# A change to a kernel

A Trainium2 kernel in Tile. Each change is traced through the code before it is run; then its result is given, and at the end why.

## The inputs

From the reference program:

~~~python
D_MODEL = 1024
BATCH = 1
SEQ = 512
DEPTH = 2
HG_HEADS = 4
HG_DIM = 64
HG_WIDTH = HG_HEADS * HG_DIM
HG_CHUNK = 64
ATT_HEADS = 4
ATT_DIM = 64
ATT_WIDTH = ATT_HEADS * ATT_DIM
IDX_HEADS = 8
IDX_DIM = 64
TOPK_MAX = 256
Q_BLOCK = 128
ROPE_THETA = 10000.0
SSM_HEADS = 8
SSM_HEADDIM = 64
SSM_WIDTH = SSM_HEADS * SSM_HEADDIM
SSM_GROUPS = 2
SSM_STATE = 128
SSM_CONV = 4
SSM_CHUNK = 128
CONV_CH = SSM_WIDTH + 2 * SSM_GROUPS * SSM_STATE
MIX_WIDTH = HG_WIDTH + ATT_WIDTH + SSM_WIDTH
IN_SPLITS = (HG_WIDTH, HG_WIDTH, HG_WIDTH, HG_WIDTH,
             ATT_WIDTH, ATT_DIM, ATT_DIM, IDX_HEADS * IDX_DIM, IDX_DIM, IDX_HEADS,
             SSM_WIDTH, CONV_CH, SSM_HEADS)
IN_WIDTH = (4 * HG_WIDTH + ATT_WIDTH + 2 * ATT_DIM + IDX_HEADS * IDX_DIM + IDX_DIM + IDX_HEADS
            + SSM_WIDTH + CONV_CH + SSM_HEADS)
D_FF = 2816
EPS = 1e-6
NEG_BIG = -1e30
kernel_name = "hybrid_hgrn2_dsa_ssd_macaron_adaln"
_drawn_inputs = setup_inputs
def setup_inputs(seed: int = 0) -> dict:
    key = jax.random.key(seed)
    ks = jax.random.split(key, 24)
    f32 = jnp.float32
    def nrm(k, shape, s):
        return jax.random.normal(k, shape, f32) * s
    x = nrm(ks[0], (BATCH, SEQ, D_MODEL), 1.0)
    c = nrm(ks[1], (BATCH, D_MODEL), 1.0)
    w_ada = nrm(ks[2], (DEPTH, D_MODEL, 9 * D_MODEL), 0.5 * D_MODEL ** -0.5)
    b_ada = nrm(ks[3], (DEPTH, 9 * D_MODEL), 0.02)
    norm_g = 1.0 + nrm(ks[4], (DEPTH, 3, D_MODEL), 0.05)
    w_ffn_gu = nrm(ks[5], (DEPTH, 2, D_MODEL, 2 * D_FF), D_MODEL ** -0.5)
    w_ffn_down = nrm(ks[6], (DEPTH, 2, D_FF, D_MODEL), D_FF ** -0.5)
    w_in = nrm(ks[7], (DEPTH, D_MODEL, IN_WIDTH), D_MODEL ** -0.5)
    w_out = nrm(ks[8], (DEPTH, MIX_WIDTH, D_MODEL), MIX_WIDTH ** -0.5)
    lb_logits = nrm(ks[9], (DEPTH, HG_WIDTH), 1.0)
    hg_norm_g = 1.0 + nrm(ks[10], (DEPTH, HG_WIDTH), 0.05)
    idx_k_norm_g = 1.0 + nrm(ks[11], (DEPTH, IDX_DIM), 0.05)
    idx_k_norm_b = nrm(ks[12], (DEPTH, IDX_DIM), 0.01)
    conv_w = nrm(ks[13], (DEPTH, SSM_CONV, CONV_CH), SSM_CONV ** -0.5)
    conv_b = nrm(ks[14], (DEPTH, CONV_CH), 0.01)
    dt0 = jnp.exp(jax.random.uniform(ks[15], (DEPTH, SSM_HEADS), f32, math.log(1e-3), math.log(1e-1)))
    dt_bias = dt0 + jnp.log(-jnp.expm1(-dt0))
    a_log = jnp.log(jax.random.uniform(ks[16], (DEPTH, SSM_HEADS), f32, 1.0, 16.0))
    d_skip = 1.0 + nrm(ks[17], (DEPTH, SSM_HEADS), 0.1)
    ssm_norm_g = 1.0 + nrm(ks[18], (DEPTH, SSM_WIDTH), 0.05)
    final_norm_g = 1.0 + nrm(ks[19], (D_MODEL,), 0.05)
    return {"x": x, "c": c, "w_ada": w_ada, "b_ada": b_ada, "norm_g": norm_g,
            "w_ffn_gu": w_ffn_gu, "w_ffn_down": w_ffn_down, "w_in": w_in, "w_out": w_out,
            "lb_logits": lb_logits, "hg_norm_g": hg_norm_g, "idx_k_norm_g": idx_k_norm_g,
            "idx_k_norm_b": idx_k_norm_b, "conv_w": conv_w, "conv_b": conv_b, "dt_bias": dt_bias,
            "a_log": a_log, "d_skip": d_skip, "ssm_norm_g": ssm_norm_g, "final_norm_g": final_norm_g}
def setup_inputs(seed=0):
    import zlib
    import numpy as np
    out = dict(_drawn_inputs(seed))
    spreads = {}
    factors = {'hg_norm_g': 7.421,
     'idx_k_norm_g': 8.0,
     'idx_k_norm_b': 8.0,
     'conv_b': 8.0,
     'd_skip': 3.173,
     'ssm_norm_g': 3.647}
    for name, (base, spread) in spreads.items():
        noise = np.random.default_rng([zlib.crc32(name.encode()), seed]).standard_normal(out[name].shape)
        drawn = base * np.exp(spread * noise) if base else spread * noise
        out[name] = __import__('jax').numpy.asarray(drawn.astype(out[name].dtype))
    for name, factor in factors.items():
        out[name] = (out[name] * factor).astype(out[name].dtype)
    return out
~~~

## The kernel

This version passes the check below. Parts that the changes do not touch are left out, as marked.

~~~python
import math
from contextlib import ExitStack
import numpy as np
import concourse.bacc as bacc
import concourse.bass as bass
import concourse.tile as tile
from concourse import mybir
from concourse.bass_utils import run_bass_kernel_spmd
F32 = mybir.dt.float32
F32R = mybir.dt.float32r
U8 = mybir.dt.uint8
AF = mybir.ActivationFunctionType
OP = mybir.AluOpType
AX = mybir.AxisListType
P = 128
D = 1024
S = 512
NF = D // P
NB = S // P
DEPTH = 2
DFF = 2816
NJ = DFF // P
EPS = 1e-6
NEG = -1e30
GONE = -3e38
TOPK = 128
IH = 8
AH = 4
SH = 8
WAHEAD = 3000
SEQ = "xwxwxwxxxxx"
WE = (1, 0, 0, 1)
KR = (3, 4)
NA = 8
SPACE = 1.0
LEVLAT = 11.0
ATTLAT = 9.0
IDXLAT = 3.6
HP = 500
ORD = 'thas'
DORD = 'hiqvc'
HOLD = 2.5
FP = (2,)
KT = (7, 10)
KO = (2, 3, 4, 5, 6, 7)
SLOTS = {"H": 16, "A": 14, "B": 19, "C": 18}
WBUF = 3
GF = (6, 7, 10, 11, 12, 13, 14, 15, 16, 17)
NU = 18
DSPLIT = ((0, 6), (6, 11))
LEVELS = (64, 32, 16, 8, 4, 2, 1)
C_UP, C_LOW, C_NEG, C_COSF, C_SINF, C_COST, C_SINT, C_END = 0, 128, 256, 384, 896, 1408, 1536, 1664
V_BADA, V_NG, V_HGG, V_SSG, V_CW, V_CB, V_DS, V_END = 0, 72, 96, 98, 102, 134, 142, 146
R_KG, R_KB, R_DTB, R_ALOG, R_END = 0, 64, 128, 136, 144
def body(nc, tc, A):
    ctx = ExitStack()
    with ctx:
        pool = lambda name, bufs, **kw: ctx.enter_context(tc.tile_pool(name=name, bufs=bufs, **kw))
        cp = pool("consts", 1)
        wp = pool("weights", 4)
        ap = pool("acts", 1)
        sp = pool("small", 2)
        pm = pool("psmm", 2, space=bass.MemoryType.PSUM)
        pq = pool("pssm", 2, space=bass.MemoryType.PSUM)
        V, ACT, PE, GP = nc.vector, nc.scalar, nc.tensor, nc.gpsimd
        def act(tag, name, dt=F32, shape=(P, S)):
            return ap.tile(list(shape), dt, name=name, tag="act" + tag, bufs=SLOTS[tag])
        def mm(name, shape=(P, S)):
            return pm.tile(list(shape), F32, name=name, tag="mm")
        def sm(name, shape=(P, S)):
            return pq.tile(list(shape), F32, name=name, tag="sm", bufs=2)
        def pair(name):
            return pq.tile([P, 2, S], F32, name=name, tag="pair", bufs=2)
        def blk(b):
            return slice(b * P, (b + 1) * P)
        with tc.high_priority(0):
            ident = cp.tile([P, P], F32, name="ident")
            nc.sync.dma_start(ident, A["ident"])
            cT = cp.tile([P, NF], F32, name="cT")
            nc.sync.dma_start(cT, A["cT"])
            vec = [cp.tile([P, V_END], F32, name=f"vec{l}") for l in range(DEPTH)]
            nc.sync.dma_start(vec[0], A["vecs"][0])
            X = []
            for f in range(NF):
                t = cp.tile([P, S], F32, name=f"x{f}")
                nc.sync.dma_start(t, A["xT"][:, f, :])
                X.append(t)
        cst = cp.tile([P, C_END], F32, name="cst")
# ... lines 89 to 95 left out
        fng = cp.tile([P, NF], F32, name="fng")
        masks = cp.tile([P, len(LEVELS), NB * 64], U8, name="masks")
        lbl = cp.tile([P, DEPTH, 2], F32, name="lbl")
        rows = [cp.tile([P, R_END], F32, name=f"rows{l}") for l in range(DEPTH)]
        def late_constants():
            nc.sync.dma_start(cst, A["cst"])
            nc.sync.dma_start(vec[1], A["vecs"][1])
            nc.sync.dma_start(fng, A["fng"])
            nc.sync.dma_start(lbl, A["lbl"])
            for l in range(DEPTH):
                nc.sync.dma_start(rows[l], A["rows"][l])
        ones = cp.tile([P, P], F32, name="ones")
        V.memset(ones, 1.0)
        mhalf = cp.tile([P, 16], F32, name="mhalf")
        V.memset(mhalf, -0.5)
        cond = cp.tile([P, NF], F32, name="cond")
        with tc.high_priority(0):
            ACT.activation(cond, cT, AF.Silu)
            crow = cp.tile([P, 2, S], F32, name="crow")
            for h in range(2):
                ps = mm("crowp")
                for k in range(4):
                    PE.transpose(ps[:, blk(k)], cond[:, 4 * h + k:4 * h + k + 1].to_broadcast([P, P]), ident)
                ACT.activation(crow[:, h], ps, AF.Copy)
        lbs = cp.tile([P, DEPTH, 2, 2], F32, name="lbs")
        def lower_bounds():
            w = cp.tile([P, 4, 2], F32, name="lbw")
            e0, e1, t0 = w[:, 0], w[:, 1], w[:, 2]
            V.tensor_tensor(t0, lbl[:, 0], lbl[:, 1], op=OP.max)
            V.tensor_tensor(e0, lbl[:, 0], t0, op=OP.subtract)
            V.tensor_tensor(e1, lbl[:, 1], t0, op=OP.subtract)
            ACT.activation(w[:, 0:2], w[:, 0:2], AF.Exp)
            V.tensor_add(t0, e0, e1)
            V.reciprocal(t0, t0)
            V.tensor_mul(e0, e0, t0)
            V.tensor_mul(e1, e1, t0)
            V.tensor_sub(lbs[:, 0, 0], e0, e0)
            V.tensor_add(t0, e0, e1)
            V.tensor_sub(lbs[:, 1, 0], t0, e0)
            for l in range(DEPTH):
                V.tensor_scalar(lbs[:, l, 1], lbs[:, l, 0], -1.0, 1.0, op0=OP.mult, op1=OP.add)
        mod = [cp.tile([P, NU, 4], F32, name=f"mod{l}") for l in range(DEPTH)]
        gsc = [cp.tile([P, 3, NF], F32, name=f"gsc{l}") for l in range(DEPTH)]
        gate_of = lambda l, i, f: mod[l][:, i * 6 + 4 + f // 4, f % 4:f % 4 + 1]
        shift_of = lambda l, i, f: mod[l][:, i * 6 + f // 2, 2 * (f % 2) + 1:2 * (f % 2) + 2]
        def ada(l, u, first=False):
            part = sp.tile([P, 4, 2], F32, name="adap", bufs=3)
            for q in range(8):
                c, h = divmod(q, 2)
                raw = act("C", "adaw")
                dma = nc.sync.dma_start(raw, A["wada"][l, u, q]).ins
                if first:
                    floor[1] = dma
                V.scalar_tensor_tensor(raw, raw, 1.0, crow[:, h], op0=OP.mult, op1=OP.mult,
                                       accum_out=part[:, c, h:h + 1])
                if first and q % 4 == 3:
                    ada_fin(l, u, part, (c - 1, c + 1))
                    yield
            if not first:
                ada_fin(l, u, part, (0, 4))
        def ada_fin(l, u, part, cs):
# ... lines 157 to 168 left out
        def ada_side(items):
            for it in items:
                if it:
                    for _ in ada(*it):
                        pass
                yield
        HS = S // 2
        half = lambda th: slice(th * HS, (th + 1) * HS)
        ssq_t = {}
        def sumsq(f, h=slice(0, S), tag="C", eng=GP):
            sq = act(tag, "sq")
            ACT.activation(sq[:, h], X[f][:, h], AF.Square)
            if f == 0:
                ssq_t["t"] = sq
            else:
                (eng if f < NF - 1 else V).tensor_add(ssq_t["t"][:, h], ssq_t["t"][:, h], sq[:, h])
        def update(f, ps, gate, nxt, done, h=slice(0, S)):
            V.scalar_tensor_tensor(X[f][:, h], ps[:, h], gate, X[f][:, h], op0=OP.mult, op1=OP.add)
            if done:
                sumsq(f, h)
            if nxt:
                xsplit(*nxt, f)
        def scaled_x(f, h):
            ACT.activation(X[f][:, h], X[f][:, h], AF.Copy, scale=fng[:, f:f + 1])
        def finish(h, prb):
            rb = act("C", "rb", shape=(P, HS))
            ACT.activation(rb, prb, AF.Copy)
            for f in range(0, NF, 2):
                t = act("C", "fin", shape=(P, 2, HS))
                V.tensor_mul(t[:, 0], X[f][:, h], prb)
                if f in FP:
                    GP.tensor_mul(t[:, 1], X[f + 1][:, h], rb)
                else:
                    V.tensor_mul(t[:, 1], X[f + 1][:, h], prb)
                (nc.sync, nc.scalar)[f // 2 % 2].dma_start(A["out"][:, f:f + 2, h], t)
        def rstd(bs, tag):
            n = len(bs)
            ps = tag("msps", (P, n))
            for i, b in enumerate(bs):
                PE.matmul(ps[:, i:i + 1], ssq_t["t"][:, blk(b)], ones[:, 0:1], start=True, stop=True)
            rs = sp.tile([P, n], F32, name="rs")
            ssq_t["mean"] = V.tensor_scalar(rs, ps, 1.0 / D, EPS, op0=OP.mult, op1=OP.add).ins
            GP.tensor_tensor(rs, rs, mhalf[:, :n], op=OP.pow)
            return rs
        def spread_rows(rs, tag):
            n = rs.shape[-1]
            rb = tag("rsb", (P, n * P))
            for i in range(n):
                PE.transpose(rb[:, blk(i)], rs[:, i:i + 1].to_broadcast([P, P]), ident)
            return rb
        def first_tiles():
            hh = [act("H", "hhi", F32R) for f in range(NF)]
            hl = [act("H", "hlo", F32R) for f in range(NF)]
            return hh, hl
        ahead = []
        def xsplit(l, i, f):
            hi, lo = act("H", "xhi", F32R), act("H", "xlo", F32R)
            g = gsc[l][:, i, f:f + 1]
            ACT.activation(hi, X[f], AF.Copy, scale=g)
            V.scalar_tensor_tensor(lo, X[f], g, hi.bitcast(F32), op0=OP.mult, op1=OP.subtract)
            ahead.append((hi, lo))
        def lead(l, i, ws, ps):
            ts = []
            with tc.high_priority(WAHEAD):
                for wh, wl, raw in ws:
                    r4 = raw.rearrange("p (a b m) -> p a b m", a=4, b=2)
                    GP.tensor_tensor(r4, r4,
                                     mod[l][:, i * 6:i * 6 + 4, 1::2][:, :, :, None].to_broadcast([P, 4, 2, P]),
                                     op=OP.mult)
                    r = act("A", "shw", shape=(P, P))
                    V.tensor_reduce(r, raw.rearrange("p (q m) -> p m q", q=NF), axis=AX.X, op=OP.add)
                    ts.append(r)
            pb = sm("pb", (P, 2))
            with tc.manual_schedule(engines={mybir.EngineType.PE}):
                for k, (xh, xl) in enumerate(ahead):
                    if k == KR[0]:
                        rs = rstd(range(NB), sm)
                    if k == KR[1]:
                        rb = act("C", "rb")
                        ACT.activation(rb, spread_rows(rs, sm), AF.Copy)
                    for (wh, wl, _), p in zip(ws, ps):
                        mm3(p, wh[:, blk(k)], wl[:, blk(k)], xh, xl, k == 0, k == NF - 1)
# ... lines 251 to 253 left out
            sb = sp.tile([P, 2], F32, name="sb")
            V.tensor_copy(sb, pb)
            hh, hl, tt = [], [], []
            with tc.manual_schedule(engines={mybir.EngineType.DVE}):
                for f in range(NF + 1):
                    if f < NF:
                        hi, t = act("H", "hhi", F32R), act("C", "ht")
                        V.scalar_tensor_tensor(t, X[f], gsc[l][:, i, f:f + 1], rb, op0=OP.mult, op1=OP.mult)
                        ACT.activation(hi, t, AF.Identity, bias=shift_of(l, i, f))
                        hh.append(hi)
                        tt.append(t)
                    if f:
# ... lines 266 to 268 left out
                        hl.append(lo)
            return hh, hl, sb, rb
        def weights(src, n, keep=False, eng=None):
            with tc.high_priority(max(0, min(WAHEAD, tc.cur_priority - floor[0]))):
                raw = wp.tile([P, n], F32, name="wraw", tag="wraw")
                nc.sync.dma_start(raw, src)
                hi = wp.tile([P, n], F32R, name="whi", tag="whi", bufs=WBUF)
                lo = wp.tile([P, n], F32R, name="wlo", tag="wlo", bufs=WBUF)
                ACT.activation(hi, raw, AF.Copy)
                (eng or V).tensor_sub(lo, raw, hi.bitcast(F32))
            return (hi, lo, raw) if keep else (hi, lo)
        clk = [0.0]
        def tick(us):
            clk[0] += us
        def weave(dense, chains):
            when = lambda e: e[0]() if callable(e[0]) else e[0]
            src, todo = [0.0, dense], [[0.0, g] for g in chains]
            while src or todo:
# ... lines 287 to 297 left out
                else:
                    todo.remove(e)
        def mm3(ps, wh, wl, xh, xl, first, last):
            tick(0.681)
            PE.matmul(ps, wh, xh, start=first, stop=False)
            PE.matmul(ps, wh, xl, start=False, stop=False)
            PE.matmul(ps, wl, xh, start=False, stop=last)
        floor = [0, None]
        def begin(pre):
            with tc.high_priority(0):
# ... lines 308 to 313 left out
                W = {}
                def product(k, j):
                    b = blk(k % 4)
                    for (wh, wl), ps in zip(W[j], pre[j]):
                        mm3(ps, wh[k // 4][:, b], wl[k // 4][:, b], hh[k], hl[k], k == 0, k == NF - 1)
                units = [ada(0, u, True) for u in range(4)]
                k = 0
                for step in SEQ:
                    if step == "x":
                        next(units[k // 2], None)
                        t = act("B", "ht")
                        GP.tensor_mul(t, X[k], rb)
                        g = dict(scale=gsc[0][:, 0, k:k + 1], bias=shift_of(0, 0, k))
                        ACT.activation(hh[k], t, AF.Identity, **g)
# ... lines 328 to 344 left out
        def first_weights(src, eng, big):
            raw = wp.tile([P, 1024], F32, name="wraw", tag="wraw")
            nc.sync.dma_start(raw, src)
            hi, lo = [], []
            if big:
                h = wp.tile([P, 1024], F32R, name="whi", tag="whi", bufs=WBUF)
                t = wp.tile([P, 1024], F32R, name="wlo", tag="wlo", bufs=WBUF)
# ... lines 352 to 354 left out
            for q in range(2):
                c = slice(q * 512, (q + 1) * 512)
                ACT.activation(hi[q], raw[:, c], AF.Copy)
                (V if eng else GP).tensor_sub(lo[q], raw[:, c], hi[q].bitcast(F32))
            return hi, lo
        def ffn(l, w, side, nxt):
            i = 2 * w
            n = NJ // 2
            pre = {}
            if l == 0 and i == 0:
                hh, hl = begin(pre)
            else:
                pre[0] = mm("pg"), sm("pu")
                hh, hl, sb, rb = lead(l, i, [weights(A["wgu"][l, w, 0, g], 1024, True) for g in range(2)], pre[0])
            for hf in range(2):
                ah, al = [], []
                for jj in range(n):
# ... lines 372 to 381 left out
                    a = act("C", "a")
                    if j == 0 and (l or i):
                        u = act("C", "u")
                        V.tensor_mul(a, pg, rb)
                        V.tensor_mul(u, pu, rb)
                        ACT.activation(a, a, AF.Silu, bias=sb[:, 0:1])
                        V.scalar_tensor_tensor(a, u, sb[:, 1:2], a, op0=OP.add, op1=OP.mult)
# ... lines 389 to 395 left out
                    al.append(lo)
                    if l == 0 and i == 0 and j == 0:
                        with tc.issue_after(floor[1]):
                            late_constants()
                    next(side, None)
                for f in range(NF):
                    pd = mm("pd")
                    ws = [weights(A["wdn"][l, w, hf, f, :, j0 * P:j1 * P], (j1 - j0) * P) for j0, j1 in DSPLIT]
                    def down(h, j0, j1):
                        for j in range(j0, j1):
                            g = j >= DSPLIT[1][0]
                            wh, wl = ws[g]
                            c = blk(j - DSPLIT[g][0])
                            mm3(pd[:, h], wh[:, c], wl[:, c], ah[j][:, h], al[j][:, h], j == 0, j == n - 1)
                    gate = gate_of(l, i, f)
                    if hf == 0 or nxt or f < NF - 1:
                        down(slice(0, S), 0, n)
                        update(f, pd, gate, nxt if hf else None, hf)
                        if hf and nxt is None:
                            scaled_x(f, slice(0, S))
                    else:
# ... lines 417 to 433 left out
        def bc(t, n, m):
            return t[:, :, None].to_broadcast([P, n, m])
        def bc(t, n, m):
            return t[:, :, None].to_broadcast([P, n, m])
        def mixer(l, nxt):
            iqp = pair("pq")
            iqp = [iqp[:, c] for c in range(2)]
            hh, hl, sb, rb = lead(l, 1, [weights(A["winF"][l, 2 + c], 1024, True) for c in range(2)], iqp)
            with tc.manual_schedule(engines={mybir.EngineType.PE}):
                mixer_woven(l, nxt, iqp, hh, hl, sb, rb)
        def mixer_woven(l, nxt, iqp, hh, hl, sb, rb):
            vc, rw = vec[l], rows[l]
# ... lines 446 to 448 left out
            b3 = lambda t: t.rearrange("p (b t) -> p b t", b=NB)
            def mark(k, lat):
                at[k] = clk[0] + lat
            def need(*ks):
                return lambda: max(at.get(k, math.inf) for k in ks)
            def need_pair(t=0.0):
                return lambda: max(t, min(pfree))
            def hold_pair(lat):
                pfree[pfree.index(min(pfree))] = clk[0] + lat
            def fm(c):
                wh, wl = weights(A["winF"][l, c], 1024, eng=GP if c in GF else None)
                ps = mm("pf")
                for k in range(NF):
                    mm3(ps, wh[:, blk(k)], wl[:, blk(k)], hh[k], hl[k], k == 0, k == NF - 1)
                    yield
                return ps
            def tm_group(name, n, kc, evac):
                ws = [weights(A[name][l, q], kc * n) for q in range(NF // kc)]
                for bp in range(2):
                    pp = mm("pt", (P, 2, n))
                    for kk in range(NF):
# ... lines 470 to 472 left out
                        for u in range(2):
                            b = 2 * bp + u
                            o = pp[:, u]
                            first = kk == 0 and u == 0
                            last = kk == NF - 1 and u == 1
                            g = dict(skip_group_check=True)
                            PE.matmul(o, hh[kk][:, blk(b)], wh[:, wk], start=first, stop=False, **g)
                            PE.matmul(o, hl[kk][:, blk(b)], wh[:, wk], start=False, stop=False, **g)
                            PE.matmul(o, hh[kk][:, blk(b)], wl[:, wk], start=False, stop=last, **g)
                        tick(0.72)
                        yield
                    evac(bp, pp)
            def rope_fm(ps, c=None, tag="A"):
                raw = act(tag, "rraw")
                if c is None:
                    ACT.activation(raw, ps, AF.Copy)
                else:
                    V.tensor_mul(raw, ps, rb)
                    ACT.activation(raw, raw, AF.Identity, bias=sb[:, c:c + 1])
                o = act(tag, "rope")
                for q in range(4):
                    d = q ^ 1
                    nc.scalar.dma_start(o[32 * q:32 * q + 32], raw[32 * d:32 * d + 32])
                V.tensor_tensor(o, o, sinF, op=OP.mult)
                GP.tensor_tensor(raw, raw, cosF, op=OP.mult)
                V.tensor_add(o, o, raw)
                return o
            kv = sp.tile([P, NB, 208], F32, name="kv", bufs=1)
            ak, av, ik, iw, dtr = (kv[:, :, c0:c1] for c0, c1 in ((0, 64), (64, 128), (128, 192), (192, 200), (200, 208)))
            iqr, aqr, kr_ = [], [], []
            def keys():
                V.tensor_scalar(iw, iw, IH ** -0.5 * 64 ** -0.5, None, op0=OP.mult)
                mean = sp.tile([P, NB], F32, name="lnm")
# ... lines 506 to 510 left out
                var = sp.tile([P, NB], F32, name="lnv")
                V.tensor_reduce(var, lsq, axis=AX.X, op=OP.add)
                V.tensor_scalar(var, var, 1.0 / 64, EPS, op0=OP.mult, op1=OP.add)
                GP.tensor_tensor(var, var, mhalf[:, :NB], op=OP.pow)
                V.tensor_tensor(ik, ik, bc(var, NB, 64), op=OP.mult)
                V.tensor_tensor(ik, ik, rw[:, None, R_KG:R_KG + 64].to_broadcast([P, NB, 64]), op=OP.mult)
                V.tensor_tensor(ik, ik, rw[:, None, R_KB:R_KB + 64].to_broadcast([P, NB, 64]), op=OP.add)
                t1 = sp.tile([P, NB, 32], F32, name="rt1")
# ... lines 519 to 523 left out
                    V.tensor_tensor(o1, x1, cosT, op=OP.mult)
                    V.tensor_tensor(o1, o1, t1, op=OP.subtract)
                    V.tensor_tensor(t1, x1, sinT, op=OP.mult)
                    V.tensor_tensor(o2, x2, cosT, op=OP.mult)
                    V.tensor_tensor(o2, o2, t1, op=OP.add)
                    ACT.activation(kr[:, :, 1], kr[:, :, 0], AF.Copy)
                    kr_.append(kr)
            xbc, sg, sz, vv = [], [], [], []
            kf, lf, hq = [], [], []
            def ropes():
                if not iqr:
                    iqr.extend(rope_fm(iqp[c], c) for c in range(2))
            def d_forget():
                for f in range(2):
                    ps = yield from fm(6 + f)
                    ropes()
                    k_, l_ = act("B", "kf"), act("B", "lf")
                    ACT.activation(l_, ps, AF.Sigmoid)
                    ACT.activation(k_, ps, AF.Sigmoid, scale=-1.0)
                    ub = lbs[:, l, 1, f:f + 1]
                    V.tensor_scalar(l_, l_, ub, lbs[:, l, 0, f:f + 1], op0=OP.mult, op1=OP.add)
                    V.tensor_scalar(l_, l_, 1e-30, None, op0=OP.max)
                    ACT.activation(k_, k_, AF.Copy, scale=ub)
                    kf.append(k_)
                    lf.append(l_)
                for f in range(2):
                    ACT.activation(lf[f], lf[f], AF.Ln)
                mark("hf", 4.0)
                for f in range(2):
                    t = act("B", "hq")
                    ACT.activation(t, (yield from fm(8 + f)), AF.Copy)
                    hq.append(t)
                mark("hq", 2.0)
            def d_index():
                def evac(bp, pp):
                    ACT.activation(kv[:, 2 * bp:2 * bp + 2], pp, AF.Copy)
                yield from tm_group("winB", 208, 4, evac)
                keys()
                ropes()
                mark("ik", 15.0)
                for c in range(2):
                    iqr.append(rope_fm((yield from fm(4 + c))))
                mark("iq", 7.0)
            def d_query():
                for c in range(2):
                    aqr.append(rope_fm((yield from fm(c)), None, "C"))
                mark("aq", 7.0)
            def d_value():
                vv[:] = [act("B", "vv", shape=(P, 2, 256)) for _ in range(2)]
                yield from tm_group("winV", 256, 4, lambda bp, pp: ACT.activation(vv[bp], pp, AF.Copy))
                mark("vv", 2.0)
            def d_conv():
                for f in range(NF):
                    ps = yield from fm(10 + f)
                    raw, t = act("C", "xraw"), act("C", "xbc")
                    cw = lambda i: vc[:, V_CW + i * 8 + f:V_CW + i * 8 + f + 1]
                    ACT.activation(raw, ps, AF.Copy)
                    ACT.activation(t, raw, AF.Identity, scale=cw(3), bias=vc[:, V_CB + f:V_CB + f + 1])
                    for s_ in range(1, 4):
                        V.scalar_tensor_tensor(t[:, s_:], raw[:, :S - s_], cw(3 - s_), t[:, s_:],
                                               op0=OP.mult, op1=OP.add)
                    ACT.activation(t, t, AF.Silu)
                    xbc.append(t)
                mark("xbc", 6.0)
            def dense():
                hold_pair(9.0)
                for c in DORD:
                    yield from dict(h=d_forget, i=d_index, q=d_query, v=d_value, c=d_conv)[c]()
                sz[:] = [act("C", "sz") for _ in range(NB)]
                for half in range(2):
                    def evac(bp, pp):
                        for u in range(2):
                            ACT.activation(sz[2 * bp + u][:, half * 256:half * 256 + 256], pp[:, u], AF.Silu)
                    yield from tm_group(f"winC{half}", 256, 4, evac)
                mark("sz", 2.0)
                sg[:] = [act("C", "sg", shape=(P, 2, 256)) for _ in range(2)]
                yield from tm_group("winG", 256, 4, lambda bp, pp: ACT.activation(sg[bp], pp, AF.Silu))
                mark("sg", 2.0)
                yield from first_out()
            selb = [None] * NB
            kT = []
            def topk():
                yield need("ik")
                for kr in kr_:
                    ps = sm("kTp")
# ... lines 609 to 613 left out
                    kT.append(t)
                mark("kT", 1.5)
                yield need("iq", "kT")
                ikT = kT[0]
                last = [0.0]
                for j in range(1, NB):
                    n = (j + 1) * P
                    acc = act("A", "iacc")
                    hs = 4 if j == 1 else 2
                    for h in range(0, IH, hs):
                        yield need_pair(last[0] + IDXLAT * hs / 2)
                        last[0] = clk[0]
                        pl = pair("ipl")
                        for i in range(hs):
# ... lines 628 to 630 left out
                        tick(0.2 + n * hs / 1200)
                        hold_pair(2.5)
                        for u in range(2):
                            rl = act("A", "irl")
                            ACT.activation(rl[:, :hs // 2 * n], pl[:, u, :hs // 2 * n], AF.Relu)
                            for i in range(hs // 2):
# ... lines 637 to 640 left out
                                else:
                                    ACT.activation(r, r, AF.Copy, scale=w)
                                    GP.tensor_tensor(acc[:, :n], acc[:, :n], r, op=OP.add)
                    GP.tensor_tensor(acc[:, blk(j)], acc[:, blk(j)], negm, op=OP.add)
                    selb[j] = acc
                    mark(f"idx{j}", 3.0)
            def select():
                for j in range(1, NB):
                    n = (j + 1) * P
                    yield need(f"idx{j}")
                    acc = selb[j]
                    m8 = sp.tile([P, 8], F32, name="m8")
# ... lines 653 to 660 left out
                    V.tensor_tensor(acc[:, blk(j)], acc[:, blk(j)], negm, op=OP.min)
                    mark(f"sel{j}", 3.0)
            Yhg = [None, None]
            def head_pair(name, kx, qx):
                ps = pair(name)
                for b in range(NB):
                    for u in range(2):
                        ph = slice(u * 64, u * 64 + 64)
                        PE.matmul(ps[:, u, blk(b)], kx[ph, blk(b)], qx[ph, blk(b)], start=True, stop=True)
                tick(1.15)
                hold_pair(HOLD)
                return ps
            def hgrn():
                yield need("hf")
                bf = []
                for f in range(2):
# ... lines 677 to 679 left out
                    bf.append(u)
                yield need("hq")
                q = hq
                v4 = lambda t, m: t.rearrange("p (g u m) -> p g u m", u=2, m=m)
                def level(m):
                    g = S // (2 * m)
                    xl = []
                    for f in range(2):
# ... lines 688 to 692 left out
                        ACT.activation(e, e, AF.Exp)
                        GP.tensor_tensor(ee[:, :, 0], ee[:, :, 0], ke[:, :, 0], op=OP.mult)
                        GP.tensor_tensor(ee[:, :, 1], ee[:, :, 1], qe[:, :, 1], op=OP.mult)
                        xl.append(e)
                    return xl
# ... lines 698 to 706 left out
                for li, m in enumerate(LEVELS):
                    xl = cur
                    for f in range(2):
                        yield need_pair(ready + 2.0 * f)
                        ps = head_pair("lsc", xl[f], xl[f])
                        for par in range(2):
                            V.copy_predicated(v4(Asc[par][f].rearrange("p b t -> p (b t)"), m)[:, :, 1],
                                              masks[:, li].rearrange("p (g m) -> p g m", m=m),
                                              v4(ps[:, par], m)[:, :, 1])
                        if f == 0 and li + 1 < len(LEVELS):
                            cur = level(LEVELS[li + 1])
                            nready = clk[0] + LEVLAT
                    ready = nready
                kd = [act("B", "kd", shape=(P, NB, P)) for _ in range(2)]
                for f in range(2):
# ... lines 722 to 724 left out
                    ACT.activation(e, e, AF.Exp)
                    GP.tensor_tensor(kf[f], kf[f], e, op=OP.mult)
                    ACT.activation(bf[f], bf[f], AF.Exp)
                    GP.tensor_tensor(q[f], q[f], bf[f], op=OP.mult)
                yield need_pair(clk[0] + 8.0)
                pkd = pair("pkd")
# ... lines 731 to 733 left out
                for f in range(2):
                    ACT.activation(kd[f], b3(pkd[:, f]), AF.Copy)
                mark("kd", 0.0)
                tick(0.9)
                hold_pair(3.0)
                St = [None, None]
                hss = sp.tile([P, NB, 4], F32, name="hss")
                for i in range(2):
                    Yhg[i] = act("B", "yhg", shape=(P, 2, 256))
                yield need("vv")
                last = 0.0
                for b in range(NB):
                    yield need_pair(last)
                    last = clk[0] + 7.0
                    hps = pair("hps")
                    po = hps[:, 0, :2 * P].rearrange("p (f c) -> p f c", f=2)
                    vb = vv[b // 2][:, b % 2]
                    if b < NB - 1:
                        for f in range(2):
                            PE.matmul(hps[:, 1, blk(f)], kd[f][:, b], vb[:, blk(f)], start=True, stop=True)
                    for f in range(2):
                        if b:
                            PE.matmul(po[:, f], q[f][:, blk(b)], St[f], start=True, stop=False,
                                      skip_group_check=True)
                        for u in range(2):
                            PE.matmul(po[:, f, u * 64:u * 64 + 64], Asc[u][f][:, b],
                                      vb[:, f * P + u * 64:f * P + u * 64 + 64], start=b == 0, stop=True,
                                      skip_group_check=True)
                    tick(1.8)
                    hold_pair(4.0)
                    if b < NB - 1:
                        for f in range(2):
                            pk = hps[:, 1, blk(f)]
                            sn = sp.tile([P, P], F32, name="hst", bufs=4)
                            GP.memset(sn, 0.0)
                            for u in range(2):
                                ph = slice(u * 64, u * 64 + 64)
                                if b == 0:
                                    V.tensor_copy(sn[ph, ph], pk[ph, ph])
                                else:
                                    V.scalar_tensor_tensor(sn[ph, ph], St[f][ph, ph],
                                                           bf[f][ph, b * P + P - 1:(b + 1) * P],
                                                           pk[ph, ph], op0=OP.mult, op1=OP.add)
                            St[f] = sn
                    o = Yhg[b // 2][:, b % 2]
                    ACT.activation(o, po.rearrange("p f c -> p (f c)"), AF.Copy)
                    sq = sp.tile([P, 4, 64], F32, name="hsq")
                    ACT.activation(sq, o.rearrange("p (h v) -> p h v", h=4), AF.Square)
                    V.tensor_reduce(hss[:, b], sq, axis=AX.X, op=OP.add)
                    V.tensor_scalar(hss[:, b], hss[:, b], 1.0 / 64, EPS, op0=OP.mult, op1=OP.add)
                    GP.tensor_tensor(hss[:, b], hss[:, b], mhalf[:, :4], op=OP.pow)
                    o3 = o.rearrange("p (h v) -> p h v", h=4)
                    V.tensor_tensor(o3, o3, bc(hss[:, b], 4, 64), op=OP.mult)
                mark("hgrn", 7.0)
            Yatt = []
            def attends():
                yield need("aq", "kT", "idx3")
                akT = kT[1]
                Yatt[:] = [act("A", "yatt", shape=(P, 2, 256)) for _ in range(2)]
                for j in range(NB):
                    n = (j + 1) * P
                    if j:
                        yield need(f"sel{j}")
                    bias = negm if j == 0 else selb[j][:, :n]
                    rsum = sp.tile([P, AH], F32, name="rsum")
                    po = sm("apo", (P, AH, 64))
                    hs = 4 if j < 2 else 2
                    for h0 in range(0, AH, hs):
# ... lines 802 to 807 left out
                        tick(0.2 + n * hs / 1200)
                        hold_pair(1.0 + hs)
                        pes = [act("A", "pexp") for _ in range(2)]
                        with tc.high_priority(HP):
                            for i in range(hs):
                                h = h0 + i
                                pe = pes[i % 2][:, i // 2 * n:i // 2 * n + n]
                                mx = sp.tile([P, 1], F32, name="amx", bufs=4)
# ... lines 816 to 831 left out
                        tick(0.22 * m)
                        hold_pair(2.0)
                        yield 3.5
                        for i in range(hs):
# ... lines 836 to 845 left out
            def ssd():
                yield need("xbc", "kd", "idx3")
                NH = NB * SH
                fl = lambda t: t.rearrange("p b h -> p (b h)")
                dt = sp.tile([P, NB, SH], F32, name="dt", bufs=1)
                V.tensor_tensor(dt, dtr, rw[:, None, R_DTB:R_DTB + SH].to_broadcast([P, NB, SH]), op=OP.add)
                u1 = sp.tile([P, NB, SH], F32, name="spu", bufs=1)
                u2 = sp.tile([P, NB, SH], F32, name="spv", bufs=1)
                u3 = sp.tile([P, NB, SH], F32, name="spw", bufs=1)
# ... lines 855 to 867 left out
                am = sp.tile([P, SH], F32, name="am")
                ACT.activation(am, rw[:, R_ALOG:R_ALOG + SH], AF.Exp)
                da = sp.tile([P, NB, SH], F32, name="da", bufs=1)
# ... lines 871 to 876 left out
                tick(0.7)
                hold_pair(2.0)
                acs = sp.tile([P, NB, SH], F32, name="acs", bufs=1)
                dec = sp.tile([P, 3, NB, SH], F32, name="dec", bufs=1)
# ... lines 881 to 883 left out
                for f in range(4):
                    GP.tensor_scalar(dsd[:, f], ident, vc[:, V_DS + f:V_DS + f + 1], None, op0=OP.mult)
                sss = sp.tile([P, NB, 2], F32, name="sss")
                def decays(b):
# ... lines 888 to 893 left out
                    tick(0.9)
                    hold_pair(4.0)
                    yield need_pair()
                    pxc = pair("pxc")
# ... lines 898 to 906 left out
                    if b < NB - 1:
# ... lines 908 to 910 left out
                        bt = sp.tile([P, 2, P], F32, name="bt")
                        ACT.activation(bt, pbt, AF.Copy)
                    hold_pair(3.0)
                    xdt = act("A", "xdt", shape=(P, SH, 64))
                    V.tensor_tensor(xdt, px.rearrange("p (h v) -> p h v", h=SH), bc(dt[:, b], SH, 64), op=OP.mult)
                    cbm = sp.tile([P, 2, P], F32, name="cbm")
# ... lines 917 to 927 left out
                def outputs(b, prev, xdt, bt, mts, ready):
# ... lines 929 to 938 left out
                    if b < NB - 1:
                        GP.tensor_tensor(xdt, xdt, bc(dec[:, 1, b], SH, 64), op=OP.mult)
                    if b:
                        yb = act("A", "yss")
                        for g in range(2):
                            PE.matmul(pf[:, g * 256:(g + 1) * 256], xbc[6 + g][:, blk(b)],
                                      prev[:, g * 4:g * 4 + 4], start=True, stop=True)
                        tick(0.87)
                        y3 = yb.rearrange("p (h v) -> p h v", h=SH)
                        V.tensor_tensor(y3, pf.rearrange("p (h v) -> p h v", h=SH), bc(dec[:, 0, b], SH, 64), op=OP.mult)
                        V.tensor_add(yb, yb, py)
                        V.tensor_mul(sz[b], sz[b], yb)
                        yb = sz[b]
                    else:
                        yb = sz[b]
                        V.tensor_mul(yb, py, sz[b])
                    hold_pair(4.0)
                    Yss.append(yb)
                    for g in range(2):
                        sq = sp.tile([P, 256], F32, name="ssq", bufs=1)
                        ACT.activation(sq, yb[:, g * 256:(g + 1) * 256], AF.Square, accum_out=sss[:, b, g:g + 1])
                    V.tensor_scalar(sss[:, b], sss[:, b], 1.0 / 256, EPS, op0=OP.mult, op1=OP.add)
                    GP.tensor_tensor(sss[:, b], sss[:, b], mhalf[:, :2], op=OP.pow)
                    for g in range(2):
                        yg = yb[:, g * 256:(g + 1) * 256]
                        V.tensor_scalar(yg, yg, sss[:, b, g:g + 1], None, op0=OP.mult)
                    if b < NB - 1:
                        yield 4.5
                        pst = mm("pst", (P, SH, 64))
                        for g in range(2):
                            PE.matmul(pst[:, g * 4:g * 4 + 4], bt[:, g], xdt[:, g * 4:g * 4 + 4], start=True, stop=True)
                        tick(0.87)
                        nx = act("C", "prev", shape=(P, SH, 64))
                        if b == 0:
                            ACT.activation(nx, pst, AF.Copy)
                        else:
                            GP.tensor_tensor(nx, prev, bc(dec[:, 2, b], SH, 64), op=OP.mult)
                            V.tensor_add(nx, nx, pst)
                        prev = nx
                    return prev
                nxt_ = yield from decays(0)
                yield need("sz")
                prev = None
                for b in range(NB):
# ... lines 983 to 986 left out
            def ycols(f, b):
                if f >= 4:
                    return Yss[b][:, blk(f - 4)]
                return (Yhg if f < 2 else Yatt)[b // 2][:, b % 2, blk(f % 2)]
            yh, yl = {}, {}
            def ysplit(f0, tag):
# ... lines 993 to 996 left out
                tick(0.9)
                hold_pair(3.0)
                for f in (f0, f0 + 1):
                    ps = pp[:, f - f0]
                    hi, lo = act(tag, "yhi", F32R), act(tag, "ylo", F32R)
                    if f in (2, 3):
                        ACT.activation(hi, ps, AF.Copy)
                        V.tensor_sub(lo, ps, hi.bitcast(F32))
                    else:
                        c = V_HGG + f if f < 2 else V_SSG + f - 4
                        sc = vc[:, c:c + 1]
                        ACT.activation(hi, ps, AF.Copy, scale=sc)
                        V.scalar_tensor_tensor(lo, ps, sc, hi.bitcast(F32), op0=OP.mult, op1=OP.subtract)
                    yh[f], yl[f] = hi, lo
            def project(ks, tile, load, nxt, last):
                for f in range(NF):
                    wh, wl, off = load(f)
                    ps = tile("po")
                    for i, k in enumerate(ks):
                        w = blk(off + i)
                        mm3(ps, wh[:, w], wl[:, w], yh[k], yl[k], i == 0, i == len(ks) - 1)
                        yield
                    update(f, ps, gate_of(l, 1, f), nxt, last)
            def first_out():
                yield need("hgrn")
                for i in range(2):
                    V.tensor_tensor(Yhg[i], Yhg[i], sg[i], op=OP.mult)
                yield need_pair(clk[0] + 2.0)
                ysplit(0, "B")
                yield 2.0
                held = []
                def load(f):
                    if f % 4 == 0:
                        held[:] = weights(A["woutA"][l, f // 4], 1024)
                    return (*held, f % 4 * 2)
# ... lines 1032 to 1038 left out
        U = lambda l, *r: [(l, u) for u in r]
# ... lines 1040 to 1045 left out
        for l in range(DEPTH):
            ffn(l, 0, ada_side(sides.get((l, 0), [])), (l, 1))
            if l == 0:
                with tc.high_priority(WAHEAD):
                    for h in range(2):
                        mraw = wp.tile([P, 4, NB * 64], F32, name="mraw", tag="wraw")
# ... lines 1052 to 1057 left out
def constants():
# ... lines 1059 to 1071 left out
    for li, m in enumerate(LEVELS):
        t = i.reshape(-1, 2, m)[:, 1].reshape(-1)[None, :]
        s = i[:, None]
        masks[:, li] = np.tile((s // (2 * m) == t // (2 * m)) & (s % (2 * m) < m), (1, NB))
    return cst, masks
def lay_out(x, c, w_ada, b_ada, norm_g, w_ffn_gu, w_ffn_down, w_in, w_out, lb_logits, hg_norm_g,
            idx_k_norm_g, idx_k_norm_b, conv_w, conv_b, dt_bias, a_log, d_skip, ssm_norm_g, final_norm_g):
    C = np.ascontiguousarray
    fm = lambda v: v.reshape(-1, P).T
    I = {}
# ... lines 1082 to 1108 left out
    F = np.concatenate([aq, iq, hf, hq, sxbc], axis=2)
    I["winF"] = C(F.reshape(DEPTH, NF, P, 18, P).transpose(0, 3, 2, 1, 4).reshape(DEPTH, 18, P, 1024))
    def tm(parts, kc):
        w = np.concatenate(parts, axis=2)
        n = w.shape[2]
        return C(w.reshape(DEPTH, NF // kc, kc, P, n).transpose(0, 1, 3, 2, 4).reshape(DEPTH, NF // kc, P, kc * n))
# ... lines 1115 to 1126 left out
def build(I):
    nc = bacc.Bacc("TRN2", target_bir_lowering=False, num_devices=1,
                   dynamic_dma_scratch_size=2048)
    A = {k: nc.dram_tensor(k, v.shape, mybir.dt.from_np(v.dtype), kind="ExternalInput").ap() for k, v in I.items()}
    A["out"] = nc.dram_tensor("out", (P, NF, S), F32, kind="ExternalOutput").ap()
    with tile.TileContext(nc, schedule_with_timeline_sim=True) as tc:
        body(nc, tc, A)
    if not nc.is_finalized():
        nc.finalize()
    return nc
def kernel(**inputs):
    I = lay_out(**{k: np.asarray(v) for k, v in inputs.items()})
    nc = build(I)
    r = run_bass_kernel_spmd(nc, [I], core_ids=[0])
    out = r.results[0]["out"]
    return np.ascontiguousarray(out.transpose(1, 0, 2).reshape(D, S).T)[None]
~~~

## The check

Each version is built for the chip and then run in the instruction-level simulator with its race detector on. The run must end, and the outputs must be finite and agree with the reference within bounds. A version can fail by a data race, a semaphore race, a deadlock, NaN or inf, wrong values, a read of memory that it has not written, or a refusal by the build. The simulator fills memory that was never written with NaN and refuses most reads of bytes that still belong to an earlier tile. Tile gives a tile its slot at its first write; tiles of one tag take their slots in the order in which the code first writes them, while other ready work may be reordered; a deadlock over slots is found when the kernel is built. The race detector takes semaphore waits and drains, with what follows from them, as order. Queue order serves between TensorE's matmuls and transposes, except in the row-tile case below; on another engine it does not order a compute instruction's write after an earlier compute instruction's read, whatever the distance. It also counts as data races, when nothing orders them, two engines on one PSUM bank and 32-partition quadrant, reads included; two matmuls from different row tiles of one tiling mode into one bank and quadrant; and two Pool instructions in which different Q7 cores both read or both write the same 16 partitions, the cores being counted from each operand's start partition. A wait on an engine's compute instruction covers its earlier compute instructions. Most reads of SBUF or PSUM bytes last written under another tensor's name are refused, padding included.

## Change 1, to the kernel above

~~~diff
--- before.py
+++ after.py
@@ -30,7 +30,7 @@
 WAHEAD = 3000
 SEQ = "xwxwxwxxxxx"
 WE = (1, 0, 0, 1)
-KR = (3, 4)
+KR = (4, 5)
 NA = 8
 SPACE = 1.0
 LEVLAT = 11.0
@@ -40,12 +40,13 @@
 ORD = 'thas'
 DORD = 'hiqvc'
 HOLD = 2.5
+RES = 5
 FP = (2,)
 KT = (7, 10)
 KO = (2, 3, 4, 5, 6, 7)
 SLOTS = {"H": 16, "A": 14, "B": 19, "C": 18}
 WBUF = 3
-GF = (6, 7, 10, 11, 12, 13, 14, 15, 16, 17)
+GF = (6, 7, 8, 9, 10, 11, 12, 13, 14, 15, 16, 17)
 NU = 18
 DSPLIT = ((0, 6), (6, 11))
 LEVELS = (64, 32, 16, 8, 4, 2, 1)
@@ -117,6 +118,9 @@
                 for k in range(4):
                     PE.transpose(ps[:, blk(k)], cond[:, 4 * h + k:4 * h + k + 1].to_broadcast([P, P]), ident)
                 ACT.activation(crow[:, h], ps, AF.Copy)
+        hst = [[cp.tile([P, P], F32, name=f"hst{i}{f}") for f in range(2)] for i in range(2)]
+        for t in hst[0] + hst[1]:
+            GP.memset(t, 0.0)
         lbs = cp.tile([P, DEPTH, 2, 2], F32, name="lbs")
         def lower_bounds():
             w = cp.tile([P, 4, 2], F32, name="lbw")
@@ -487,7 +491,7 @@
                 if c is None:
                     ACT.activation(raw, ps, AF.Copy)
                 else:
-                    V.tensor_mul(raw, ps, rb)
+                    tc.keep_in_program_order(V.tensor_mul(raw, ps, rb))
                     ACT.activation(raw, raw, AF.Identity, bias=sb[:, c:c + 1])
                 o = act(tag, "rope")
                 for q in range(4):
@@ -536,7 +540,6 @@
             def d_forget():
                 for f in range(2):
                     ps = yield from fm(6 + f)
-                    ropes()
                     k_, l_ = act("B", "kf"), act("B", "lf")
                     ACT.activation(l_, ps, AF.Sigmoid)
                     ACT.activation(k_, ps, AF.Sigmoid, scale=-1.0)
@@ -549,6 +552,7 @@
                 for f in range(2):
                     ACT.activation(lf[f], lf[f], AF.Ln)
                 mark("hf", 4.0)
+                ropes()
                 for f in range(2):
                     t = act("B", "hq")
                     ACT.activation(t, (yield from fm(8 + f)), AF.Copy)
@@ -586,7 +590,7 @@
                     xbc.append(t)
                 mark("xbc", 6.0)
             def dense():
-                hold_pair(9.0)
+                hold_pair(16.0)
                 for c in DORD:
                     yield from dict(h=d_forget, i=d_index, q=d_query, v=d_value, c=d_conv)[c]()
                 sz[:] = [act("C", "sz") for _ in range(NB)]
@@ -764,8 +768,7 @@
                     if b < NB - 1:
                         for f in range(2):
                             pk = hps[:, 1, blk(f)]
-                            sn = sp.tile([P, P], F32, name="hst", bufs=4)
-                            GP.memset(sn, 0.0)
+                            sn = hst[b % 2][f]
                             for u in range(2):
                                 ph = slice(u * 64, u * 64 + 64)
                                 if b == 0:
@@ -953,6 +956,8 @@
                         yb = sz[b]
                         V.tensor_mul(yb, py, sz[b])
                     hold_pair(4.0)
+                    if b == NB - 1:
+                        mark("tail", 0.0)
                     Yss.append(yb)
                     for g in range(2):
                         sq = sp.tile([P, 256], F32, name="ssq", bufs=1)
@@ -1010,6 +1015,8 @@
                     yh[f], yl[f] = hi, lo
             def project(ks, tile, load, nxt, last):
                 for f in range(NF):
+                    if not last and f == RES:
+                        yield need("tail")
                     wh, wl, off = load(f)
                     ps = tile("po")
                     for i, k in enumerate(ks):
~~~

### Trace

1. The diff, hunk by hunk.
 - `KR` (3,4) to (4,5): the k at which `lead` calls `rstd` and `spread_rows` (tag `sm`).
 - `RES = 5`: new constant, used in `project`.
 - `GF` gains 8 and 9: the `lo` subtraction for `fm(8)`, `fm(9)` moves from V to GP.
 - `hst`: four [128,128] F32 tiles in `cp`, zeroed once by GP.
 - `rope_fm`: the V multiply that reads `ps` and `rb` is wrapped in `tc.keep_in_program_order`.
 - `d_forget`: `ropes()` moves from after `fm(6)` to after `mark("hf", 4.0)`.
 - `dense`: `hold_pair(9.0)` to 16.0, a build-time clock number.
 - `hgrn`: `sn` is `hst[b % 2][f]`; the rotating tile (`bufs=4`) and its per-block memset go.
 - `outputs`: `mark("tail", 0.0)` at b = 3.
 - `project`: `yield need("tail")` at f = 5 when not `last`.

2. `KR`. Is k = 5 reached? `ahead` receives a pair per f from `xsplit`, so NF = 8 entries and k runs 0..7. At k = 4 `rs` is made; at k = 5 `spread_rows(rs, sm)` uses it, and `ACT.activation(rb, ...)` writes `rb` before the loop `for f in range(NF + 1)` reads it. For `sm` with two slots, in `ffn` `pu` is written at k = 0, `msps` at k = 4, `rsb` at k = 5. `pu` holds one slot, while `msps` dies at `V.tensor_scalar(rs, ps, ...)`, which needs only the four matmuls already on PE; `rsb` then takes its slot. Its transposes depend on `rs`, which comes from V and GP, not from later PE work. The PE order is acyclic. `pb`'s matmuls are among left-out lines and are not touched.

3. `GF`. Is the subtraction legal on GP? `(eng or V).tensor_sub(lo, raw, hi.bitcast(F32))` has three SBUF tiles from `wp`, all from partition 0, with no PSUM operand. The Trainium skill says GpSimd has no PSUM access but does elementwise work in SBUF with core k on partitions 16k to 16k+15; every operand starts at 0, so cores share no partitions. Chunks 6 and 7 already take the form. `lo` keeps its F32R dtype and the PE matmuls wait on GP in place of V through the tile's dependency. Rounding is unchanged in any way that matters, a plain FP32 difference.

4. `hst`, space and names. Old: 4 × 512 B = 2048 B in `sp`. New: 4 × 512 B in `cp`. No growth. Names are `hst00`, `hst01`, `hst10`, `hst11`, so with `bufs=1` no two share a slot, as with `x{f}`.

5. `hst`, contents. Are all bytes read by PE defined? `PE.matmul(po[:, f], q[f][:, blk(b)], St[f], ...)` reads all 128×128. The diagonal blocks `sn[ph, ph]` for ph = 0..63 and 64..127 are written by V for each b below 3; off-diagonals are only ever written by `GP.memset(t, 0.0)`. No other line writes them, so they remain zero in both layers. The V writes overlap the memset's bytes, a GP-to-V order that Tile tracks by access.
 Trips: b = 0 copies into `hst[0][f]`. b = 1 reads `hst[0]` on PE and V, writes `hst[1]`. b = 2 reads `hst[1]`, writes `hst[0]`. b = 3 reads `hst[0]` on PE and writes nothing. Layer 1 starts with `tensor_copy` at b = 0, so no state carries over. Source and destination never coincide.

6. `hst`, orders. The removed rotation gave fresh slots, so which waits now protect overwrites? At b = 2, V writes `hst[0][f]` after PE read it at b = 1: an access in the tile's history on another engine, hence a semaphore. V itself read `hst[0][f]` at b = 1; queue order would not serve for that write-after-read. The b = 2 instruction for the same f, u reads `St[f][ph, ph]` in `hst[1]`, written by the very b = 1 instruction that did the earlier read, so its wait on that write covers the read. In layer 1, the b = 1 write of `hst[1]` follows the b = 2 V read of layer 0; it waits on layer 1's b = 0 copy, a later V instruction. V's only read of `hst[0]` is at b = 1, already covered. Partition starts 0 and 64 are the same in `St`, `bf`, `pk` and `sn`.

7. Moved `ropes()`. Who reads or reuses `iqp` and `rb` meanwhile? `iqp` is the first `pair` tile of the mixer, of two slots. Its reads are `V.tensor_mul(raw, ps, rb)`. Between the old and the new place lie `fm(6)` evacuation and `fm(7)`; these use `mm` and tag B. Could a chain take pairs first and block? `hgrn` waits on "hf", `topk` on "ik", `attends` on "aq", `ssd` on "xbc". "hf" is marked and `ropes()` follows without a yield, so no chain is traced before the reads. Later pair tiles therefore follow in program order a release that does not depend on them. Tag A first writes keep their order, since `d_forget` writes only B. `rb` in C lives longer, but no C tile is first written in `d_forget`. `iqr` is filled with c = 0, 1 before `d_index` appends 2, 3, because `DORD` starts with h; its own `ropes()` call is then a no-op.

8. `keep_in_program_order`. Could it close a cycle? By its name it should keep a V instruction in program order. Earlier V work in the mixer consists of `lead`, the two forget chunks and, for c = 1, the first rope, whose inputs are traced earlier; the multiply's inputs, `iqp` and `rb`, come from `lead`. A traced order of this kind has every producer before its consumer, so no data dependency closes a cycle here; waits for slots are a separate matter. The method's definition is not printed, and no printed line shows what argument type it takes; this stays a residual build risk.

9. `need("tail")`. Does the build-time weave stall? `dense` reaches `first_out` after "sz" and "sg" are marked, and `project(... last false)` stops at f = 5. "tail" is marked by `outputs` at b = 3 in `ssd`, which needs "xbc", "kd", "idx3", "sz": "xbc" and "sz" precede `first_out`; "kd" comes from `hgrn`, already complete because `first_out` yields `need("hgrn")`; "idx3" needs "ik" and "iq" from `d_index`. No printed wait in `ssd` is for anything `dense` does after f = 5. `dense` already yields a callable with infinite time for "hgrn", so that form is served. The scheduler's lines 287 to 297 and the loop at 983 to 986 are left out.

10. Slots held over that pause. At f = 5 the weights `held` were loaded at f = 4, so one `whi`/`wlo` pair of three is held; the printed chains load no weights. No `po` is open, since the yield precedes `tile("po")`, so `pst` in `mm` is free to rotate. The four `yhi`/`ylo` tiles in B last longer, but `hgrn`, the large B user, is finished. `ssd` prints A and C only. X[5..7] merely receive the same additions later, before the final projection.

11. `mark` and `hold_pair` emit no instruction; they alter tracing order only, and dependencies follow the new order.

12. Weighing: the riskiest new access is the overwrite of `hst[0][f]` at b = 2. It is closed by the read of `St[f]` on V, whose wait covers the earlier V read, and by the tracked PE read. The remaining doubts are the unseen method and the unseen weave lines. No fault was found; the forecast is that the version will pass.

Verdict before the run: it passes the check (chance of passing: 84 in 100).

### Result

The version passed the check.

## Why change 1 passed

A near version deadlocked:

~~~text
DeadlockException: Deadlock detected!
Tile hst_122 (needed by I-126, InstMemset from kernel.py::123) is waiting for a slot of tag 'hst' (without tag= or offset=, a tile's tag is its name) of pool 'consts' (bufs=1); all of that tag's slots are held by hst_121.
Tile whi_4895 (needed by I-4897, InstActivation from kernel.py::281) is waiting for a slot of tag 'whi' (without tag= or offset=, a tile's tag is its name) of pool 'weights' (bufs=3); all of that tag's slots are held by whi_4661, whi_4743, whi_4827.
[cut]
~~~

From that version to this one:

~~~diff
--- before.py
+++ after.py
@@ -119,5 +119,5 @@
                     PE.transpose(ps[:, blk(k)], cond[:, 4 * h + k:4 * h + k + 1].to_broadcast([P, P]), ident)
                 ACT.activation(crow[:, h], ps, AF.Copy)
-        hst = [[cp.tile([P, P], F32, name="hst") for _ in range(2)] for _ in range(2)]
+        hst = [[cp.tile([P, P], F32, name=f"hst{i}{f}") for f in range(2)] for i in range(2)]
         for t in hst[0] + hst[1]:
             GP.memset(t, 0.0)
~~~

`cp = pool("consts", 1)` gives one slot per tag, and a tile without `tag=` takes its name as tag, as the near version's message says. All four `hst` tiles must live at once: `for t in hst[0] + hst[1]: GP.memset(t, 0.0)` first-writes all four, while `hgrn` still reads and writes them through `hst[b % 2][f]` in both layers. Here `name=f"hst{i}{f}"` yields four names, so four tags with one slot each.

The near version differs only in `name="hst"`. There hst_121 takes the one slot and hst_122, needed by the `InstMemset` I-126, waits for it. The first tile cannot be released before its uses in `hgrn`, and those depend on work that also needs the remaining tiles, so the wait never ends. The `whi_4895` line is likely a consequence: weights pile up behind stalled work. The deciding rule comes from the message, with the pool size from the code.

Reuse without a fresh slot also holds. At b = 2 the write to `hst[0][f]` reads `hst[1][f]`, which the b = 1 instruction wrote after reading `hst[0][f]`. Only the `ph, ph` blocks are ever rewritten, so the zeros elsewhere survive.

On a chip. No chip run of this version is shown, and a pass in the simulator leaves that open.

The trace in hindsight. Step 4 decided it: four distinct names with `bufs=1`, so "no two share a slot", which is exactly the line whose loss deadlocked the near version. Step 6's chain of waits recounts correctly: V reads `hst[0]` at b = 1 alone, since b = 3 updates nothing. Steps 7, 9 and 10 rested partly on left-out lines of `weave`, `ssd` and `ysplit`, and step 8 on an unprinted method. The pass settles that `tc.keep_in_program_order` builds with this argument and that the wait for "tail" does not stall the build.

To carry over. When a rotating tile is replaced by several long-lived tiles in a `bufs=1` pool, check that each gets its own name or tag, or that the tile call passes a large enough `bufs=`, because without that equal names share the single slot and the second first write waits for the first tile's release.
